# A change to a kernel

A Trainium2 kernel in Tile. Each change is traced through the code before it is run; then its result is given, and at the end why.

## The inputs

From the reference program:

~~~python
D_MODEL = 1024
BATCH = 1
SEQ = 1024
DEPTH = 2
HEAD_DIM = 64
SB_HEADS = 8
SB_WIDTH = SB_HEADS * HEAD_DIM
NSA_HEADS = 8
NSA_KV_HEADS = 2
NSA_GROUP = NSA_HEADS // NSA_KV_HEADS
NSA_WIDTH = NSA_HEADS * HEAD_DIM
NSA_KV_WIDTH = NSA_KV_HEADS * HEAD_DIM
CMP_LEN = 32
CMP_STRIDE = 16
CMP_HIDDEN = 128
SLC_BLOCK = 64
SLC_TOPK = 8
WINDOW = 256
Q_BLOCK = 128
ROPE_THETA = 10000.0
EPS = 1e-6
NEG = -1e30
FORCE = 1e4
IN_SIZES = (SB_WIDTH, SB_WIDTH, SB_WIDTH, SB_WIDTH,
            NSA_WIDTH, NSA_KV_WIDTH, NSA_KV_WIDTH, NSA_KV_WIDTH, NSA_KV_WIDTH, NSA_KV_WIDTH, NSA_KV_WIDTH,
            NSA_WIDTH, 3 * NSA_HEADS, D_MODEL, D_MODEL)
N_IN = sum(IN_SIZES)
kernel_name = "hybrid_stickbreaking_nsa_adaln"
_drawn_inputs = setup_inputs
def setup_inputs(seed: int = 0) -> dict:
    key = jax.random.key(seed)
    ks = jax.random.split(key, 24)
    L, D, d = DEPTH, D_MODEL, HEAD_DIM
    nrm = lambda k, shape, s: jax.random.normal(k, shape, jnp.float32) * s
    return {
        "x": nrm(ks[0], (BATCH, SEQ, D), 1.0),
        "c": nrm(ks[1], (BATCH, D), 1.0),
        "ada_w": nrm(ks[2], (L, D, 3 * D), 0.5 * D ** -0.5),
        "ada_b": nrm(ks[3], (L, 3 * D), 0.01),
        "norm_g": 1.0 + nrm(ks[4], (L, D), 0.02),
        "w_in": nrm(ks[5], (L, D, N_IN), D ** -0.5),
        "q_norm_g": 1.0 + nrm(ks[6], (L, d), 0.02),
        "kc_norm_g": 1.0 + nrm(ks[7], (L, d), 0.02),
        "ks_norm_g": 1.0 + nrm(ks[8], (L, d), 0.02),
        "kw_norm_g": 1.0 + nrm(ks[9], (L, d), 0.02),
        "cmp_pe_k": nrm(ks[10], (L, CMP_LEN, d), 0.1),
        "cmp_w1_k": nrm(ks[11], (L, CMP_LEN * d, CMP_HIDDEN), (CMP_LEN * d) ** -0.5),
        "cmp_w2_k": nrm(ks[12], (L, CMP_HIDDEN, d), CMP_HIDDEN ** -0.5),
        "cmp_pe_v": nrm(ks[13], (L, CMP_LEN, d), 0.1),
        "cmp_w1_v": nrm(ks[14], (L, CMP_LEN * d, CMP_HIDDEN), (CMP_LEN * d) ** -0.5),
        "cmp_w2_v": nrm(ks[15], (L, CMP_HIDDEN, d), CMP_HIDDEN ** -0.5),
        "w_proj_a": nrm(ks[16], (L, SB_WIDTH, D), SB_WIDTH ** -0.5),
        "w_proj_b": nrm(ks[17], (L, NSA_WIDTH, D), NSA_WIDTH ** -0.5),
        "w_out": nrm(ks[18], (L, D, D), D ** -0.5),
    }
def setup_inputs(seed=0):
    import zlib
    import numpy as np
    out = dict(_drawn_inputs(seed))
    spreads = {}
    factors = {'ada_b': 8.0,
     'norm_g': 8.0,
     'q_norm_g': 8.0,
     'kc_norm_g': 8.0,
     'ks_norm_g': 8.0,
     'kw_norm_g': 8.0,
     'cmp_pe_k': 8.0,
     'cmp_w1_k': 5.159,
     'cmp_w2_k': 4.986,
     'cmp_pe_v': 8.0}
    for name, (base, spread) in spreads.items():
        noise = np.random.default_rng([zlib.crc32(name.encode()), seed]).standard_normal(out[name].shape)
        drawn = base * np.exp(spread * noise) if base else spread * noise
        out[name] = __import__('jax').numpy.asarray(drawn.astype(out[name].dtype))
    for name, factor in factors.items():
        out[name] = (out[name] * factor).astype(out[name].dtype)
    return out
~~~

## The kernel

This version passes the check below. Parts that the changes do not touch are left out, as marked.

~~~python
import numpy as np
import concourse.bass as bass
from concourse import mybir
F32 = mybir.dt.float32
F32R = mybir.dt.float32r
BF16 = mybir.dt.bfloat16
I32 = mybir.dt.int32
AF = mybir.ActivationFunctionType
ALU = mybir.AluOpType
AX = mybir.AxisListType
PSUM = bass.MemoryType.PSUM
DRAM = bass.MemoryType.DRAM
P = 128
S = 1024
D = 1024
KD = D // P
NT = S // P
HD = 64
NEG = -1e30
# ... lines 20 to 25 left out
def make_consts():
    parts = []
    def put(name, a):
# ... lines 29 to 31 left out
        parts.append(a)
    p = np.arange(P)
    put("ident", np.eye(P))
# ... lines 35 to 39 left out
    put("b_mask", np.concatenate([np.where(k > q, 0.0, NEG), zero, zero, zero, causal], axis=1))
# ... lines 41 to 46 left out
    add = np.where(j > cur, NEG, 0.0)
    add = np.where((j == 0) | (j == cur - 1), 1e4, add)
    add = np.where(j == cur, 2e4, add)
    put("imp_keep", np.where((j > cur) | (j == 0) | (j == cur - 1) | (j == cur), 0.0, 1.0))
    put("imp_add", add)
# ... lines 52 to 56 left out
    pos = np.arange(S).reshape(NT, P).T
# ... lines 58 to 62 left out
    put("sin_c", s)
    return np.ascontiguousarray(np.concatenate(parts, axis=1))
CONSTS = make_consts()
NMASK = CONST_COLS["cos"][0]
class Trunk:
    def __init__(self, tc, I, O, depth=2, dbg=None):
        self.tc, self.nc, self.I, self.O, self.depth = tc, tc.nc, I, O, depth
        self.dbg = dbg or {}
        self.n = 0
        self.fill = []
# ... lines 73 to 79 stand in the diff
        self.tail = 0.15
        self.rpd = 7.0
        self.nh0 = 6.0
        self.nhd = 2.5
        self.lag = 3
        self.wbufs = 4
        self.rawb = 3
        self.wb = 6
        self.trb = 3
        self.scb = 2
        self.adb = 5
    def tl(self, pool, shape, dt, tag, **k):
        self.n += 1
        return pool.tile(list(shape), dt, tag=tag, name=f"{tag}_{self.n}", **k)
    def cst(self, name):
        a, b = CONST_COLS[name]
        return self.consts[:, a - 2 * P:b - 2 * P]
    def load_consts(self):
        nc = self.nc
        nc.sync.dma_start(self.consts, self.I["consts"][:, 2 * P:NMASK])
        strict = self.tl(self.stage, [P, 512], F32, "sz")[:, :P]
        nc.sync.dma_start(strict, self.I["consts"][:, P:2 * P])
        nc.vector.tensor_copy(self.identb, self.ident)
        nc.vector.tensor_copy(self.mask["m_strict"], strict)
        nc.vector.tensor_copy(self.mask["m_causal"], self.cst("b_mask")[:, 512:640])
    def split(self, src, hi, lo):
        nc = self.nc
        nc.scalar.copy(hi, src)
        nc.vector.tensor_tensor(lo, src, hi.bitcast(F32), ALU.subtract)
    def rsqrt(self, pool, ss, n, inv, tag, on_pool=False):
# ... lines 110 to 114 left out
        nc.vector.tensor_scalar(v, ss, inv, EPS, ALU.mult, ALU.add)
        nc.vector.tensor_scalar(yi, v.bitcast(I32), 1, None, ALU.logical_shift_right)
        nc.vector.tensor_scalar(yi, yi, -1, 0x5F3759DF, ALU.mult, ALU.add)
        y = yi.bitcast(F32)
        for _ in range(3):
            if on_pool:
                nc.gpsimd.tensor_tensor(t, y, y, ALU.mult)
                nc.gpsimd.tensor_tensor(t, t, v, ALU.mult)
                nc.gpsimd.tensor_scalar(t, t, -0.5, 1.5, ALU.mult, ALU.add)
                nc.gpsimd.tensor_tensor(y, y, t, ALU.mult)
            else:
                nc.vector.tensor_tensor(t, y, y, ALU.mult)
                nc.vector.scalar_tensor_tensor(t, t, -0.5, v, ALU.mult, ALU.mult)
                nc.vector.scalar_tensor_tensor(y, t, 1.5, y, ALU.add, ALU.mult)
# ... lines 129 to 142 left out
    def split_raw(self, raw):
        n = raw.shape[2]
        w = self.tl(self.wpool, [P, 2, 2, 280], F32R, "w", bufs=self.wb)
# ... lines 146 to 149 left out
    def mm3_gen(self, ps, pairs, cost):
        nc = self.nc
        n = len(pairs)
        for x, ((lh, ll), (rh, rl)) in enumerate(pairs):
# ... lines 154 to 163 left out
    def n_pairs(self, w, t, act, ncols):
        hi, lo = act[t // 4]
        sl = slice(t % 4 * P, t % 4 * P + P)
# ... lines 167 to 169 left out
        ps = self.tl(self.pproj, [P, 512], F32, "proj", bufs=2)
# ... lines 171 to 173 left out
        ps = self.tl(self.pproj, [P, 512], F32, "proj", bufs=2)[:, :ncols]
        self.run_gen(self.mm3_gen(ps, self.n_pairs(w, t, act, ncols), 0.000417 * ncols))
        return ps
    def n_units(self, w, ts, act, ncols):
        ps = [self.tl(self.pproj, [P, 512], F32, "proj", bufs=2)[:, :ncols] for _ in ts]
        gens = [self.mm3_gen(p, self.n_pairs(w, t, act, ncols), 0.000417 * ncols) for p, t in zip(ps, ts)]
        for g in gens:
            for _ in range(3 * KD - 3):
# ... lines 182 to 185 left out
    def tick(self, us):
        self.clock += us
        while self.later and self.later[0][0] <= self.clock:
            self.later.pop(0)[2]()
    def defer(self, us, f):
        self.seq += 1
        self.later.append((self.clock + us, self.seq, f))
# ... lines 193 to 208 left out
    def pump(self, us):
        self.debt += us
# ... lines 211 to 219 left out
    def drain_fill(self, kind=None):
        while any(kind in (None, k) for k, _ in self.fill):
            self.run_gen(self.fill.pop(0)[1])
        self.debt = 0.0
    def run_jobs(self, jobs):
        for n in range(len(jobs) + 1):
            B = jobs[n - 1][1] if n else []
            A = jobs[n][0] if n < len(jobs) else []
            us = jobs[n - 1][2] if n else self.start_us
            merged = []
            for x in range(max(len(A), len(B))):
                merged += A[x:x + 1] + B[x:x + 1]
            for f in merged:
                f()
                self.pump(us * (1 - self.tail) / len(merged))
            self.pump(us * self.tail)
    def run(self):
        tc, nc, I = self.tc, self.nc, self.I
        with tc.tile_pool(name="const", bufs=1) as cp, \
# ... lines 239 to 248 left out
            self.ident = self.tl(cp, [P, P], F32, "ident")
# ... lines 250 to 260 left out
            for l in range(self.depth):
                dst = self.O["out"] if l == self.depth - 1 else self.tl(self.dram, [S, D], F32, f"x{l + 1}")
                act = self.layer(l, act, xsrc, dst)
                xsrc = dst
    def vectors(self, pool, l):
# ... lines 266 to 272 left out
        pt = self.tl(self.ptr, [P, 512], F32, "tr", bufs=self.trb)
        nc.tensor.transpose(pt[:, 0:n], rows, self.ident[0:n, 0:n])
        cols = self.tl(pool, [P, 32], F32, "vcols")
        nc.vector.tensor_copy(cols[:, 0:n], pt[:, 0:n])
# ... lines 277 to 280 left out
    def mod_part(self, pool, l, part, sc, tag, steps):
        nc = self.nc
        acc = self.tl(pool, [P, D], F32, tag, bufs=1)
        def step(k):
# ... lines 285 to 288 left out
            else:
                nc.vector.scalar_tensor_tensor(acc, a, sc[:, k:k + 1], acc, ALU.mult, ALU.add)
        for k in range(KD):
            steps.append(lambda k=k: step(k))
        return acc
    def mod_cols(self, acc, pool=None, tag="proj", bufs=2, k0=0, k1=KD):
        ps = self.tl(pool or self.pproj, [P, 512], F32, tag, bufs=bufs)
        for k in range(k0, k1):
            self.nc.tensor.matmul(ps[:, k:k + 1], acc[:, k * P:(k + 1) * P], self.ones[:, 0:1], start=True, stop=True)
        return ps[:, 0:KD]
    def mod_ab(self, l, pool, steps):
        nc, I = self.nc, self.I
        sc = self.sc
        B = self.tl(self.lay, [P, KD], F32, "Bcol", bufs=2)
        A = self.tl(self.lay, [P, KD], F32, "Acol", bufs=2)
        ab, gn = self.vectors(pool, l)
        self.mods[l] = (A, B)
        def fin(part, ps):
            if part == 1:
                nc.vector.scalar_tensor_tensor(A, ps, 1.0, ab[:, 1], ALU.add, ALU.add)
                nc.vector.tensor_tensor(A, A, gn, ALU.mult)
            else:
                nc.vector.tensor_tensor(B, ps, ab[:, 0], ALU.add)
# ... lines 312 to 316 left out
    def mod_gate(self, l, pool, steps):
# ... lines 318 to 322 left out
        def rows():
            for h in range(2):
                ps = self.tl(self.pproj, [P, 512], F32, "proj", bufs=2)
                nc.tensor.matmul(ps, self.ones, acc[:, h * 512:(h + 1) * 512], start=True, stop=True)
                nc.vector.tensor_tensor(gate[:, h * 512:(h + 1) * 512], ps, gate[:, h * 512:(h + 1) * 512], ALU.add)
# ... lines 328 to 342 left out
        ps = self.tl(self.ptr, [P, 512], F32, "tr", bufs=self.trb)
# ... lines 344 to 346 left out
    def modulate(self, pool, src, a, b, hi, lo, bufs=2, on_scalar=False):
# ... lines 348 to 356 left out
    def norm_first(self):
        tc, nc, I = self.tc, self.nc, self.I
        rope = self.open_rope(0)
        with tc.tile_pool(name="norm0", bufs=1, reuse_waits="tile") as pool:
            A = self.tl(self.lay, [P, KD], F32, "Acol", bufs=2)
            B = self.tl(self.lay, [P, KD], F32, "Bcol", bufs=2)
# ... lines 363 to 376 left out
            def add(part, k0, k1):
# ... lines 378 to 469 left out
    def norm_half(self, l, pool, x4, half):
        nc = self.nc
        A, B = self.mods[l]
# ... lines 473 to 516 left out
    def rope_raw(self, pool, ps, rt, t, kinds, ss, tag, bufs):
# ... lines 518 to 526 left out
        for kd in range(kinds):
            h = slice(kd * per, (kd + 1) * per)
            A = rt[:, 0, t, kd:kd + 1].to_broadcast([P, per, HD])
            nc.vector.tensor_tensor(t2[:, h], x[:, h], A, ALU.mult)
            for o in range(2):
                B = rt[:, 1, t, kd:kd + 1, o * 32:o * 32 + 32].to_broadcast([P, per, 32])
# ... lines 533 to 537 left out
    def compress_in(self, ps, half, xs):
        st = self.pair()
# ... lines 540 to 562 left out
    def compress(self, pool, l, kv, xs, then):
# ... lines 564 to 567 left out
        nc.sync.dma_start(w2, I["cmp_w2_" + kv][l])
        pt = self.tl(self.ptr, [P, 512], F32, "tr", bufs=self.trb)
        nc.tensor.transpose(pt[:, 0:16], pe, self.ident[0:16, 0:16])
        pv = pt[:, 0:16].rearrange("p (n j) -> p j n", j=8)
        self.split(pv, xs[:, 0, :, 2, 0:2], xs[:, 1, :, 2, 0:2])
        def hidden():
            ws = self.take()
            ps = self.tl(self.pav, [P, 512], F32, "av", bufs=1)[:, 0:192]
            pairs = []
            for j in range(16):
                a, b = j // 4, j % 4
                c = (b % 2) * P
                pairs.append(((ws[a][:, 0, b // 2, c:c + P], ws[a][:, 1, b // 2, c:c + P]),
# ... lines 581 to 586 left out
            nc.vector.tensor_scalar(u, ps[:, 0:128], bias, None, ALU.add)
            nc.scalar.activation(sg, u, AF.Sigmoid)
            nc.vector.tensor_tensor(u, u, sg, ALU.mult)
            def out():
                po = self.tl(self.pav, [P, 512], F32, "av", bufs=1)[:, 0:64]
# ... lines 592 to 595 left out
    def early(self, l, act):
# ... lines 597 to 600 left out
        with tc.tile_pool(name=f"mod{l}", bufs=1, side="right", reuse_waits="tile") as mods:
            pool = early.__enter__()
            rtk, rtq, rtc = self.rope
            nc.gpsimd.memset(self.VCS.bitcast(F32), 0.0)
            w = None if self.first else self.take()
            xs = []
            for u in range(2):
# ... lines 608 to 610 left out
                xs.append(x)
# ... lines 612 to 615 left out
            def qk_unit(w, kinds, rt, row0):
                for th in range(2):
                    ss = self.tl(pool, [P, 16], F32, "rpss", bufs=2)
                    raw = []
                    for x in range(4):
                        t = th * 4 + x
                        ps = self.n_unit(w, t, act, 256)
                        raw.append(self.rope_raw(pool, ps, rt, t, kinds, ss[:, x * 4:x * 4 + 4], "rp", 6))
                    r = self.rsqrt(pool, ss, 16, 1.0 / HD, "rp")
                    for x in range(4):
                        nc.vector.tensor_tensor(raw[x], raw[x],
                                                r[:, x * 4:x * 4 + 4].unsqueeze(2).to_broadcast([P, 4, HD]), ALU.mult)
                    def store(raw=raw, th=th):
                        for tp in range(2):
                            pt = self.tl(self.ptr, [P, 512], F32, "tr", bufs=self.trb)
                            for pr in range(2):
                                for x in range(2):
                                    nc.tensor.transpose(
                                        pt[:, pr * 256 + x * P:pr * 256 + x * P + P],
                                        raw[tp * 2 + x][:, pr * 2:pr * 2 + 2].rearrange("p a b -> p (a b)"), self.ident)
                            st = self.pair()
                            self.split(pt, st[:, 0], st[:, 1])
                            c = (th * 2 + tp) * 256
                            for a in range(2):
                                r = row0 + a * P
                                nc.sync.dma_start(QK[:, r:r + P, c:c + 256].rearrange("l p t -> p l t"),
                                                  st[:, :, a * 256:a * 256 + 256].bitcast(F32))
# ... lines 643 to 645 left out
            def got_k(pk):
# ... lines 647 to 652 left out
                def store():
                    pt = self.tl(self.ptr, [P, 512], F32, "tr", bufs=self.trb)
                    nc.tensor.transpose(pt[:, 0:P], R.rearrange("p a b -> p (a b)"), self.ident)
                    self.split(pt[:, 0:P], self.KCS[:, 0], self.KCS[:, 1])
                self.defer(6.0, store)
            def got_v(pv):
                vv = self.tl(pool, [P, 2, HD], F32R, "vv")
                self.split(pv, vv[:, 0], vv[:, 1])
                for g in range(2):
                    for par in range(2):
                        nc.sync.dma_start(self.VCS[par * 64:par * 64 + 64, g, par, :].bitcast(F32),
# ... lines 664 to 666 left out
            for t in range(NT):
                ps = self.n_unit(w, t, act, 280)
                self.store_v(ps, t, 8)
                nc.scalar.activation(self.G[:, t, :], ps[:, 256:280], AF.Sigmoid)
# ... lines 671 to 675 left out
            for z in range(4):
# ... lines 677 to 682 left out
                for u in range(2):
                    for half in range(2):
                        ps = self.t_unit(w, u, half, act)
                        s = self.tl(self.stage, [P, 512], F32, "sz")
# ... lines 687 to 696 left out
                        self.z_store = nc.sync.dma_start(self.SZ[r0:r0 + P, half * 512:half * 512 + 512], s)
                if z == 0:
# ... lines 699 to 703 left out
                    self.kv, self.qs, self.qkv = {}, {}, {}
                    loads = self.nsa_first()
            for _ in loads:
# ... lines 707 to 710 left out
    def store_v(self, ps, t, h0):
# ... lines 712 to 715 left out
        nc.sync.dma_start(self.VD[t * P:(t + 1) * P, h0:h0 + 4, :], vt.bitcast(F32))
    def load_stack_k(self, pool, row, tag="kk"):
        nc = self.nc
        k = self.tl(pool, [P, 2, S], F32R, tag)
# ... lines 720 to 727 left out
    def scores(self, q, k, c0, c1, masks):
        nc = self.nc
        n = c1 - c0
        ps = self.tl(self.psc, [P, 512], F32, "sc", bufs=self.scb)[:, :n]
        nc.tensor.matmul(ps, q, k[:, 0, c0:c1], start=True, stop=False)
        nc.tensor.matmul(ps, q, k[:, 1, c0:c1], start=False, stop=not masks)
        for x, (c, m) in enumerate(masks):
# ... lines 735 to 737 left out
    def transposed(self, pool, blocks):
        nc = self.nc
        pt = self.tl(self.ptr, [P, 512], F32, "tr", bufs=self.trb)
        for x, b in enumerate(blocks):
            if b is not None:
                nc.tensor.transpose(pt[:, x * P:x * P + P], b, self.ident)
        hi = self.tl(pool, [P, 512], F32R, "wh", bufs=self.wbufs)
        lo = self.tl(pool, [P, 512], F32R, "wl", bufs=self.wbufs)
        live = [x for x, b in enumerate(blocks) if b is not None]
        runs = []
        for x in live:
            if runs and runs[-1][1] == x:
                runs[-1][1] = x + 1
            else:
                runs.append([x, x + 1])
        for a, b in runs:
            self.split(pt[:, a * P:b * P], hi[:, a * P:b * P], lo[:, a * P:b * P])
        return hi, lo
    def av(self, ps, items, first, last):
        nc = self.nc
        n = len(items)
        for x, (lhsT, hi, lo, (a, b), (c, d)) in enumerate(items):
            nc.tensor.matmul(ps[:, c:d], lhsT, hi[:, a:b], start=(first and x == 0), stop=False, skip_group_check=True)
            nc.tensor.matmul(ps[:, c:d], lhsT, lo[:, a:b], start=False, stop=(last and x == n - 1),
                             skip_group_check=True)
    def finish_pair(self, pool, o, row, m, gate_row):
        nc = self.nc
        sz = self.tl(pool, [P, 256], F32, "szl", bufs=1)
        nc.sync.dma_start(sz, self.SZ[gate_row:gate_row + P, m * 256:m * 256 + 256])
        nc.vector.tensor_tensor(o, o, sz, ALU.mult)
        nc.sync.dma_start(self.AD[row:row + P, m * 256:m * 256 + 256], o)
    def merge(self, pool, ps, o, par):
        nc = self.nc
        a = par * 64
        b = 64 - a
        t = self.tl(pool, [P, 256], F32, "mt", bufs=1)
        nc.scalar.copy(t[a:a + 64], ps[b:b + 64, 0:256])
        nc.vector.tensor_tensor(o[a:a + 64], ps[a:a + 64, 0:256], t[a:a + 64], ALU.add)
    def nsa_load_kv(self, g):
        if g < 2:
            pool = self.kvq_pool
            self.kv[g] = (self.load_stack_k(pool, 1536 + g * 64), self.load_stack_k(pool, 1664 + g * 64),
                          self.load_v(pool, 8 + g), self.load_v(pool, 10 + g))
    def nsa_first(self):
# ... lines 782 to 790 left out
        self.kv[0] = (ks, kw, vs, self.load_v(pool, 10))
        yield
    def nsa_load_q(self, n):
# ... lines 794 to 802 left out
        self.qs[n] = q
# ... lines 804 to 806 left out
    def sb_load(self, head):
# ... lines 808 to 811 left out
        q = self.tl(self.kvq_pool, [P, S], F32R, "q")
        for hl in range(2):
            self.nc.scalar.dma_start(q[hl * 64:hl * 64 + 64].bitcast(F32), self.QK[hl, head * 64:head * 64 + 64, :])
        self.qkv[head] = (q, k, v)
    def nsa(self, l):
        tc, nc = self.tc, self.nc
        with tc.tile_pool(name=f"nsa{l}", bufs=2, reuse_waits="tile") as pool:
            kv, qs, cmp = self.kv, self.qs, {}
            load_kv, load_q = self.nsa_load_kv, self.nsa_load_q
            def cmp_job(n):
                g, m = n // 4, n % 4
                st = {"sel": [None, None], "pg": [None, None]}
# ... lines 824 to 857 stand in the diff
        i = 2 * m + x
        nn = 8 * (i + 1)
        ps = self.tl(self.psc, [P, 512], F32, "sc", bufs=self.scb)[:, 0:8 * nn].rearrange("p (h l n) -> p h l n", h=4, l=2)
        for h in range(4):
            nc.tensor.matmul(ps[:, h], q[:, h, x * P:x * P + P], self.KCS[:, :, g * 64:g * 64 + nn],
                             start=True, stop=True)
        mk = self.cst("m_cmp")[:, 64 - 8 * i:64 - 8 * i + nn]
        s = self.tl(pool, [P, 4, nn], F32, "cs", bufs=1)
        mx = self.tl(pool, [P, 4], F32, "cmx")
        rs = self.tl(pool, [P, 4], F32, "crs")
        nc.vector.tensor_tensor(s, ps[:, :, 0], mk.unsqueeze(1).to_broadcast([P, 4, nn]), ALU.add)
        nc.vector.tensor_tensor(s, ps[:, :, 1], s, ALU.add)
        nc.vector.tensor_reduce(mx, s, AX.X, ALU.max)
        nc.vector.tensor_tensor(s, s, mx.unsqueeze(2).to_broadcast([P, 4, nn]), ALU.subtract)
        nc.scalar.activation(s, s, AF.Exp)
        nc.vector.tensor_reduce(rs, s, AX.X, ALU.add)
# ... lines 874 to 898 stand in the diff
    def nsa_select(self, pool, i, p, nn):
        nc = self.nc
        im = self.tl(pool, [P, 72], F32, "im", bufs=1)
        nc.gpsimd.memset(im, 0.0)
        nc.vector.tensor_reduce(im[:, 1:1 + nn], p.rearrange("p h n -> p n h"), AX.X, ALU.add)
        b = self.tl(pool, [P, 16], F32, "ib")
        nc.vector.tensor_reduce(b, im[:, 1:65].rearrange("p (j r) -> p j r", r=4), AX.X, ALU.add)
        nc.vector.tensor_tensor(b, b, im[:, 0:64:4], ALU.add)
        a = (i - 4) * 16
        nc.vector.tensor_tensor(b, b, self.cst("imp_keep")[:, a:a + 16], ALU.mult)
        nc.vector.tensor_tensor(b, b, self.cst("imp_add")[:, a:a + 16], ALU.add)
        top = self.tl(pool, [P, 8], F32, "itop")
        nc.vector.max(top, b)
        rep = self.tl(pool, [P, 16], F32, "irep")
        nc.vector.match_replace(rep, top, b, -2e30)
# ... lines 914 to 994 stand in the diff
            if a < m:
                stages.append((
                    lambda a=a: [es()[x][:, kt * P:kt * P + P] for kt in (2 * a, 2 * a + 1) for x in range(2)],
                    lambda a=a: [(v()[:, 2 * a, :], (0, 256), (0, 256)), (v()[:, 2 * a + 1, :], (256, 512), (0, 256))]))
            else:
                k = 2 * a * P
                stages.append((
                    lambda k=k: [es()[0][:, k:k + P], es()[1][:, k:k + P], es()[1][:, k + P:k + 2 * P]],
                    lambda a=a: [(v()[:, 2 * a, :], (0, 256), (0, 256)),
                                 (v()[:, 2 * a + 1, :], (256, 384), (128, 256))]))
        return stages
    def pipeline(self, pool, stages, ps, first):
        tr = {}
        n = len(stages)
        def t(a):
            tr[a] = self.transposed(pool, stages[a][0]())
        def c(a):
            hi, lo = tr.pop(a)
            self.av(ps(), [(v, hi, lo, r, o) for v, r, o in stages[a][1]()], first and a == 0, a == n - 1)
        out = []
        g = self.lag
        for a in range(n + g):
            if a < n:
                out.append(lambda a=a: t(a))
            if a >= g:
                out.append(lambda a=a: c(a - g))
        return out
    def sb(self, l):
        tc, nc = self.tc, self.nc
        with tc.tile_pool(name=f"sb{l}", bufs=2, reuse_waits="tile") as pool:
            qkv = self.qkv
            def job(head, m, st):
                hs = {}
                A, B = [], []
                for x in range(2):
                    A += self.sb_scores(pool, m, x, lambda: qkv[head], hs)
                def begin():
                    if m == 0:
                        self.sb_load(head + 1)
                    hs["ps"] = self.tl(self.pav, [P, 512], F32, "av", bufs=1)
                bursts = self.pipeline(pool, self.av_stages(pool, m, lambda: (hs["e", 0], hs["e", 1]),
                                                            lambda: qkv[head][2]), lambda: hs["ps"], True)
                B.append(lambda: (begin(), bursts[0]()))
                B += bursts[1:]
                def fin():
                    if head % 2 == 0:
                        st[m] = self.tl(pool, [P, 256], F32, f"o{m}", bufs=1)
                    self.merge(pool, hs["ps"], st[m], head % 2)
                    if head % 2 == 1:
                        self.finish_pair(pool, st[m], head // 2 * 128, m, 512 + head // 2 * 128)
                B.append(fin)
                return A, B, self.sb_us[m]
            jobs = []
            st = {}
            for head in range(8):
                for m in range(4):
                    jobs.append(job(head, m, st))
            self.run_jobs(jobs)
    def sb_scores(self, pool, m, x, qkv, hs):
        nc = self.nc
        i = 2 * m + x
        nk = (i + 1) * P
        def chunk(c0):
            q, k, _ = qkv()
            if c0 == 0:
                hs["e", x] = self.tl(pool, [P, S], F32, "E", bufs=4)
                hs["c", x] = self.tl(pool, [P, S + 8], F32, "C", bufs=3)
                nc.gpsimd.memset(hs["c", x][:, nk:nk + 1], 1.0)
            e, c = hs["e", x], hs["c", x]
            c1 = min(nk, c0 + 512)
            ps = self.scores(q[:, i * P:i * P + P], k, c0, c1, [(i * P, "m_strict")] if c1 == nk else [])
            nc.scalar.activation(c[:, c0:c1], ps, AF.Sigmoid, scale=-(HD ** -0.5))
            nc.scalar.activation(e[:, c0:c1], ps, AF.Sigmoid, scale=HD ** -0.5)
            if c1 == nk:
                rev = c[:, nk - 1::-1]
                nc.vector.tensor_tensor_scan(rev, rev, rev, 1.0, ALU.mult, ALU.bypass)
                nc.vector.tensor_tensor(e[:, 0:nk], e[:, 0:nk], c[:, 1:nk + 1], ALU.mult)
        return [lambda c0=c0: chunk(c0) for c0 in range(0, nk, 512)]
    def queue_projections(self, l, act):
        nc = self.nc
        def t_group(what, r0):
            w = self.take()
            for u in range(2):
                for half in range(2):
                    ps = self.tl(self.pproj, [P, 512], F32, "proj", bufs=2)
                    yield from self.mm3_gen(ps, self.t_pairs(w, u, half, act), 0.213)
                    r = slice(r0 + u * P, r0 + u * P + P)
                    c = slice(half * 512, half * 512 + 512)
# ... lines 1083 to 1086 left out
                    else:
                        s = self.tl(self.stage, [P, 512], F32, "sz")
                        nc.scalar.copy(s, ps)
                        nc.sync.dma_start(self.MD[r, c], s)
        def v_group(h0):
            w = self.take()
            for t in range(NT):
                ps = self.tl(self.pproj, [P, 512], F32, "proj", bufs=2)[:, 0:256]
                yield from self.mm3_gen(ps, self.n_pairs(w, t, act, 256), 0.107)
                self.store_v(ps, t, h0)
        for a in range(2):
            self.fill += [("sb", t_group("qk", 512 + a * 256)), ("sb", t_group("qk", a * 256)), ("sb", v_group(a * 4))]
        for a in range(8):
            self.fill.append(("gate", t_group("m", a * 256)))
    def plan_layer(self, l):
# ... lines 1102 to 1107 left out
        def kv(c0, gates):
            def f(kc):
                r = [(win[:, kc:kc + 2, c0:c0 + 512].rearrange("p k (s c) -> p k s c", c=256)[:, :, :, 0:128],
                      0, 256, 128)]
                if gates:
                    r.append((win[:, kc:kc + 2, NG:NG + 24], 256, 280, 0))
                return r
            return lambda: self.load_group(f, 280 if gates else 256)
# ... lines 1116 to 1123 left out
        p = [raw(KC) if l == 0 else cols(KC), kv(KS, False), kv(VS, True), lambda: self.w1_group(l, "k"), cols(NQ),
# ... lines 1125 to 1129 left out
        for _ in range(1 if l == self.depth - 1 else 2):
            p += [proj(c * 256) for c in range(4)] + [outp(c * 256) for c in range(4)]
        self.plan += p
    def output(self, l, xsrc, dst):
# ... lines 1134 to 1136 left out
        def load(half):
            hi, lo = ab[half]
            steps = []
            for k0, k1 in ((4, 8), (0, 3), (3, 4)):
                nc.gpsimd.dma_start(lo[:, k0:k1, :].bitcast(F32), self.AD[k0 * P:k1 * P, half * 512:half * 512 + 512]
                                    .rearrange("(k p) t -> p k t", p=P))
                steps += [lambda k=k: self.split(lo[:, k].bitcast(F32), hi[:, k], lo[:, k]) for k in range(k0, k1)]
# ... lines 1144 to 1149 left out
        with tc.tile_pool(name=f"out{l}", bufs=1, reuse_waits="tile") as pool:
            for halves in ([(0, 1)] if last else [(0,), (1,)]):
# ... lines 1152 to 1171 left out
                for c in range(4):
# ... lines 1173 to 1175 left out
                    for half in halves:
                        for t4 in range(4):
# ... lines 1178 to 1185 left out
                            done = nc.vector.tensor_tensor(o, r, xr, ALU.add)
# ... lines 1187 to 1190 left out
                if rope:
                    for _ in rope:
                        pass
                    rope = None
                if not last:
                    nxt.append(self.norm_half(l + 1, pool, x4, halves[0]))
            self.flush()
        return nxt
    def y_unit(self, pool, w, u, half, ab, r0, y, ku, steps):
        nc = self.nc
        t = []
        for x, ks in ((1, range(4, 8)), (0, range(0, 4))):
# ... lines 1203 to 1211 left out
            t.append(gt)
        nc.vector.tensor_tensor(t[0], t[0], t[1], ALU.add)
        self.split(t[0], y[0][:, ku], y[1][:, ku])
    def layer(self, l, act, xsrc, dst):
        self.QK = self.tl(self.dram, [2, 1792, S], F32, f"QK{l}")
        self.VD = self.tl(self.dram, [S, 12, P], F32, f"VD{l}")
        self.SZ = self.tl(self.dram, [1024, S], F32, f"SZ{l}")
        self.MD = self.tl(self.dram, [2048, S], F32, f"MD{l}")
        self.AD = self.tl(self.dram, [1024, S], F32, f"AD{l}")
        self.G = self.tl(self.lay, [P, NT, 24], F32, "G")
        self.KCS = self.tl(self.lay, [P, 2, P], F32R, "KCS")
        self.VCS = self.tl(self.lay, [P, 2, 2, P], F32R, "VCS")
# ... lines 1224 to 1229 left out
        return self.output(l, xsrc, dst)
_INS = ["x", "c", "ada_w", "ada_b", "norm_g", "w_in", "q_norm_g", "kc_norm_g", "ks_norm_g", "kw_norm_g",
        "cmp_pe_k", "cmp_w1_k", "cmp_w2_k", "cmp_pe_v", "cmp_w1_v", "cmp_w2_v", "w_proj_a", "w_proj_b", "w_out"]
def build(nc, arrays):
    import concourse.tile as tile
    aps = {k: nc.dram_tensor(f"in_{k}", a.shape, mybir.dt.from_np(a.dtype), kind="ExternalInput").ap()
           for k, a in arrays.items()}
    out = nc.dram_tensor("out_0", (S, D), F32, kind="ExternalOutput").ap()
    with tile.TileContext(nc) as tc:
        Trunk(tc, aps, {"out": out}, depth=arrays["w_in"].shape[0]).run()
# ... lines 1240 to 1246 stand in the diff
    build(nc, arrays)
    r = run_bass_kernel_spmd(nc, [{f"in_{k}": a for k, a in arrays.items()}], core_ids=[0])
    return r.results[0]["out_0"].reshape(1, S, D)
~~~

## The check

Each version is built for the chip and then run in the instruction-level simulator with its race detector on. The run must end, and the outputs must be finite and agree with the reference within bounds. A version can fail by a data race, a semaphore race, a deadlock, NaN or inf, wrong values, a read of memory that it has not written, or a refusal by the build. The simulator fills memory that was never written with NaN and refuses most reads of bytes that still belong to an earlier tile. Tile gives a tile its slot at its first write; tiles of one tag take their slots in the order in which the code first writes them, while other ready work may be reordered; a deadlock over slots is found when the kernel is built.

## Change 1, to the kernel above

~~~diff
--- before.py
+++ after.py
@@ -73,7 +73,7 @@
         self.debt = 0.0
         self.clock, self.seq, self.later = 0.0, 0, []
         self.plan, self.at, self.loaded = [], 0, {}
-        self.nsa_us = (1.97, 4.16, 5.85, 7.05)
+        self.nsa_us = (1.5, 2.4, 3.85, 4.5, 5.6, 6.1, 6.85, 7.3)
         self.sb_us = (1.34, 2.87, 4.77, 6.04)
         self.cmp_us = 1.48
         self.start_us = 3.0
@@ -824,34 +824,34 @@
                 cmp[n] = st
                 return ([lambda x=x: self.nsa_cmp(pool, g, m, x, qs[n], st) for x in range(2)],
                         [lambda: None] * 2 + [lambda: self.nsa_cmp_t(pool, st)], self.cmp_us)
-            def head_job(n, h, st):
+            def pair_job(n, hp, x, st):
                 g, m = n // 4, n % 4
                 hs = {}
                 A, B = [], []
-                if h == 0:
+                if hp == 0 and x == 0:
                     A.append(lambda: load_q(n + 1))
-                if m == 3 and h == 3:
+                if m == 3 and hp == 1 and x == 1:
                     A.append(lambda: load_kv(g + 1) if g == 0 else self.sb_first())
-                for x in range(2):
-                    A += self.nsa_scores(pool, g, m, h, x, lambda: qs[n], lambda: kv[g], cmp[n], hs)
-                B.append(lambda: self.nsa_scale(pool, g, m, h, hs, cmp[n]))
-                B += self.nsa_av(pool, g, m, h, lambda: kv[g], cmp[n], hs)
+                for r in range(2):
+                    A += self.nsa_scores(pool, g, m, hp * 2 + r, r, x, lambda: qs[n], lambda: kv[g], cmp[n], hs)
+                B.append(lambda: self.nsa_scale(pool, g, m, hp, x, hs))
+                B += self.nsa_av(pool, g, m, hp, x, lambda: kv[g], cmp[n], hs)
                 def fin():
-                    if h % 2 == 0:
-                        st["o"] = self.tl(pool, [P, 256], F32, "o")
-                    self.merge(pool, hs["ps"], st["o"], h % 2)
-                    if h % 2 == 1:
-                        hd = g * 4 + h - 1
-                        self.finish_pair(pool, st["o"], 512 + hd * 64, m, hd * 64)
+                    if x == 0:
+                        st["o"] = self.tl(pool, [64, 2, 256], F32, "o")
+                    self.nsa_merge(pool, hs["ps"], st["o"][:, :, x * P:x * P + P])
+                    if x == 1:
+                        self.nsa_finish(pool, st["o"], g * 4 + hp * 2, m)
                 B.append(fin)
-                return A, B, self.nsa_us[m]
+                return A, B, self.nsa_us[2 * m + x]
             jobs = [cmp_job(0)]
             for n in range(8):
-                st = {}
-                for h in range(4):
-                    if h == 2 and n + 1 < 8:
-                        jobs.append(cmp_job(n + 1))
-                    jobs.append(head_job(n, h, st))
+                for hp in range(2):
+                    st = {}
+                    for x in range(2):
+                        if hp == 1 and x == 0 and n + 1 < 8:
+                            jobs.append(cmp_job(n + 1))
+                        jobs.append(pair_job(n, hp, x, st))
             self.run_jobs(jobs)
     def nsa_cmp(self, pool, g, m, x, q, st):
         nc = self.nc
@@ -874,25 +874,29 @@
         nc.vector.reciprocal(rs, rs)
         if i == 0:
             nc.vector.tensor_tensor(s, s, self.cst("v_cmp").unsqueeze(1).to_broadcast([P, 4, 8]), ALU.mult)
-        pg = self.tl(pool, [P, 4, 64], F32, "cpg")
+        pg = self.tl(pool, [P, 2, 2, 64], F32, "cpg")
         if nn < 64:
-            nc.vector.memset(pg[:, :, nn:64], 0.0)
+            nc.vector.memset(pg[:, :, :, nn:64], 0.0)
+        pr = pg.rearrange("p r h n -> p h r n")[:, :, :, 0:nn]
+        sr = s.rearrange("p (h r) n -> p h r n", r=2)
+        def wide(f):
+            return f.rearrange("p (h r) -> p h r", r=2).unsqueeze(3).to_broadcast([P, 2, 2, nn])
         gates = self.G[:, i, g * 4:g * 4 + 4]
         if i >= 4:
             nc.vector.tensor_tensor(s, s, rs.unsqueeze(2).to_broadcast([P, 4, nn]), ALU.mult)
             st["sel"][x] = self.nsa_select(pool, i, s, nn)
-            nc.vector.tensor_tensor(pg[:, :, 0:nn], s, gates.unsqueeze(2).to_broadcast([P, 4, nn]), ALU.mult)
+            nc.vector.tensor_tensor(pr, sr, wide(gates), ALU.mult)
         else:
             gr = self.tl(pool, [P, 4], F32, "cgr")
             nc.vector.tensor_tensor(gr, rs, gates, ALU.mult)
-            nc.vector.tensor_tensor(pg[:, :, 0:nn], s, gr.unsqueeze(2).to_broadcast([P, 4, nn]), ALU.mult)
+            nc.vector.tensor_tensor(pr, sr, wide(gr), ALU.mult)
         st["pg"][x] = pg
     def nsa_cmp_t(self, pool, st):
         pt = self.tl(self.ptr, [P, 512], F32, "tr", bufs=self.trb)
         for x in range(2):
-            for hp in range(2):
-                self.nc.tensor.transpose(pt[:, hp * 256 + x * P:hp * 256 + x * P + P],
-                                         st["pg"][x][:, hp * 2:hp * 2 + 2].rearrange("p a b -> p (a b)"), self.ident)
+            for r in range(2):
+                self.nc.tensor.transpose(pt[:, x * 256 + r * P:x * 256 + r * P + P],
+                                         st["pg"][x][:, r].rearrange("p a b -> p (a b)"), self.ident)
         st["ch"] = self.tl(pool, [P, 512], F32R, "ch")
         st["cl"] = self.tl(pool, [P, 512], F32R, "cl")
         self.split(pt, st["ch"], st["cl"])
@@ -914,81 +918,92 @@
         nc.vector.tensor_tensor(rep, rep, b, ALU.is_equal)
         nc.vector.tensor_scalar(rep, rep, NEG, None, ALU.mult)
         return rep
-    def nsa_scores(self, pool, g, m, h, x, q, kv, cm, hs):
+    def nsa_scores(self, pool, g, m, h, r, x, q, kv, cm, hs):
         nc = self.nc
         i = 2 * m + x
         nk = (i + 1) * P
         k0 = max(0, i - 2) * P
         n = nk - k0
         def begin():
-            hs["e", x] = self.tl(pool, [P, S], F32, "E", bufs=4)
-            hs["w", x] = self.tl(pool, [P, 384], F32, "ew", bufs=4)
-            hs["mx", x] = self.tl(pool, [P, 3], F32, "mx", bufs=4)
-            if x == 0:
+            hs["e", r] = self.tl(pool, [P, S], F32, "E", bufs=4)
+            hs["w", r] = self.tl(pool, [P, 384], F32, "ew", bufs=4)
+            hs["mx", r] = self.tl(pool, [P, 3], F32, "mx", bufs=4)
+            if r == 0:
                 hs["rs"] = self.tl(pool, [P, 2, 2], F32, "rs")
             return q()[:, h, x * P:x * P + P]
         def row():
             qt = begin()
             ps = self.scores(qt, kv()[0], 0, nk, [])
-            nc.vector.tensor_tensor_reduce(hs["e", x][:, 0:nk], ps, self.cst("b_mask")[:, 640 - nk:640], -1.0, 3e38,
-                                           ALU.add, ALU.min, hs["mx", x][:, 1:2])
+            nc.vector.tensor_tensor_reduce(hs["e", r][:, 0:nk], ps, self.cst("b_mask")[:, 640 - nk:640], -1.0, 3e38,
+                                           ALU.add, ALU.min, hs["mx", r][:, 1:2])
         def half(c):
             qt = begin() if c == 0 else q()[:, h, x * P:x * P + P]
             c1 = min(nk, c * 512 + 512)
             b = c1 - c * 512
-            mx = hs["mx", x]
+            mx = hs["mx", r]
             ps = self.scores(qt, kv()[0], c * 512, c1, [(i * P, "m_causal")] if c == 1 else [])
             bias = cm["sel"][x][:, c * 8:c * 8 + b // 64].unsqueeze(2).to_broadcast([P, b // 64, 64])
             nc.vector.tensor_tensor_reduce(
-                hs["e", x][:, c * 512:c1].rearrange("p (a b) -> p a b", b=64),
+                hs["e", r][:, c * 512:c1].rearrange("p (a b) -> p a b", b=64),
                 ps.rearrange("p (a b) -> p a b", b=64), bias, -1.0,
                 3e38 if c == 0 else mx[:, 0:1], ALU.add, ALU.min, mx[:, c:c + 1])
         def win():
-            e, ew, mx, rs = hs["e", x], hs["w", x], hs["mx", x], hs["rs"]
+            e, ew, mx, rs = hs["e", r], hs["w", r], hs["mx", r], hs["rs"]
             ps = self.scores(q()[:, h, x * P:x * P + P], kv()[1], k0, nk, [])
             mask = self.cst("b_mask").rearrange("p (a b) -> p a b", b=P)
             nc.vector.tensor_tensor_reduce(
                 ew[:, 0:n].rearrange("p (a b) -> p a b", b=P), ps.rearrange("p (a b) -> p a b", b=P),
                 mask[:, 0:5:2] if n == 384 else mask[:, 5 - n // P:5], -1.0, 3e38, ALU.add, ALU.min, mx[:, 2:3])
             nc.scalar.activation(e[:, 0:nk], e[:, 0:nk], AF.Exp, bias=mx[:, 1:2], scale=-1.0,
-                                 accum_out=rs[:, 0, x:x + 1])
+                                 accum_out=rs[:, 0, r:r + 1])
             nc.scalar.activation(ew[:, 0:n], ew[:, 0:n], AF.Exp, bias=mx[:, 2:3], scale=-1.0,
-                                 accum_out=rs[:, 1, x:x + 1])
+                                 accum_out=rs[:, 1, r:r + 1])
         return ([row] if i < 4 else [lambda: half(0), lambda: half(1)]) + [win]
-    def nsa_scale(self, pool, g, m, h, hs, cm):
-        nc = self.nc
+    def nsa_scale(self, pool, g, m, hp, x, hs):
+        nc = self.nc
+        i = 2 * m + x
         f = self.tl(pool, [P, 2, 2], F32, "f")
         nc.vector.reciprocal(f, hs["rs"])
-        gates = self.G[:, 2 * m:2 * m + 2, :].rearrange("p i (b h) -> p b i h", h=8)[:, 1:3, :, g * 4 + h]
+        h0 = g * 4 + hp * 2
+        gates = self.G[:, i, :].rearrange("p (b h) -> p b h", h=8)[:, 1:3, h0:h0 + 2]
         nc.vector.tensor_tensor(f, f, gates, ALU.mult)
-        for x in range(2):
-            nk = (2 * m + x + 1) * P
-            n = min(nk, 384)
-            e, ew = hs["e", x], hs["w", x]
-            nc.vector.tensor_scalar(e[:, 0:nk], e[:, 0:nk], f[:, 0, x:x + 1], None, ALU.mult)
-            nc.scalar.mul(ew[:, 0:n], ew[:, 0:n], f[:, 1, x:x + 1])
+        nk = (i + 1) * P
+        n = min(nk, 384)
+        for r in range(2):
+            e, ew = hs["e", r], hs["w", r]
+            nc.vector.tensor_scalar(e[:, 0:nk], e[:, 0:nk], f[:, 0, r:r + 1], None, ALU.mult)
+            nc.scalar.mul(ew[:, 0:n], ew[:, 0:n], f[:, 1, r:r + 1])
         hs["ps"] = self.tl(self.pav, [P, 512], F32, "av", bufs=1)
-    def nsa_cmp_av(self, g, h, hs, cm):
-        c = (h // 2) * 256
-        self.av(hs["ps"], [(self.VCS[:, g, h % 2, :], cm["ch"], cm["cl"], (c, c + 256), (0, 256))], False, False)
-    def nsa_av(self, pool, g, m, h, kv, cm, hs):
-        stages = self.av_stages(pool, m, lambda: (hs["e", 0], hs["e", 1]), lambda: kv()[2])
-        def wb(kt, x):
-            i = 2 * m + x
-            k0 = max(0, i - 2)
-            return hs["w", x][:, (kt - k0) * P:(kt - k0) * P + P]
-        if m > 0:
-            a = 2 * m
-            stages.append((lambda: [wb(a - 1, 0), wb(a - 1, 1), wb(a, 0), wb(a, 1)],
-                           lambda: [(kv()[3][:, a - 1, :], (0, 256), (0, 256)), (kv()[3][:, a, :], (256, 512), (0, 256))]))
-            stages.append((lambda: [wb(a - 2, 0), wb(a + 1, 1)],
-                           lambda: [(kv()[3][:, a - 2, :], (0, 128), (0, 128)),
-                                    (kv()[3][:, a + 1, :], (128, 256), (128, 256))]))
-        else:
-            stages.append((lambda: [wb(0, 0), wb(0, 1), wb(1, 1)],
-                           lambda: [(kv()[3][:, 0, :], (0, 256), (0, 256)), (kv()[3][:, 1, :], (256, 384), (128, 256))]))
+    def nsa_cmp_av(self, g, hp, x, hs, cm):
+        c = x * 256
+        self.av(hs["ps"], [(self.VCS[:, g, hp, :], cm["ch"], cm["cl"], (c, c + 256), (0, 256))], False, False)
+    def nsa_av(self, pool, g, m, hp, x, kv, cm, hs):
+        i = 2 * m + x
+        k0 = max(0, i - 2)
+        units = [("e", 2, kt, kt) for kt in range(i + 1)] + [("w", 3, kt, kt - k0) for kt in range(k0, i + 1)]
+        stages = []
+        for a in range(0, len(units), 2):
+            us = units[a:a + 2]
+            stages.append((
+                lambda us=us: [hs[w, r][:, c * P:c * P + P] for w, _, _, c in us for r in range(2)],
+                lambda us=us: [(kv()[v][:, kt, :], (y * 256, y * 256 + 256), (0, 256))
+                               for y, (_, v, kt, _) in enumerate(us)]))
         bursts = self.pipeline(pool, stages, lambda: hs["ps"], True)
-        return bursts[:-1] + [lambda: (self.nsa_cmp_av(g, h, hs, cm), bursts[-1]())]
+        return bursts[:-1] + [lambda: (self.nsa_cmp_av(g, hp, x, hs, cm), bursts[-1]())]
+    def nsa_merge(self, pool, ps, o):
+        nc = self.nc
+        t = self.tl(pool, [64, 256], F32, "mt", bufs=1)
+        nc.scalar.copy(t, ps[64:128, 0:256])
+        nc.vector.tensor_tensor(o, ps[0:64, 0:256].rearrange("p (h t) -> p h t", h=2),
+                                t.rearrange("p (h t) -> p h t", h=2), ALU.add)
+    def nsa_finish(self, pool, o, hd, m):
+        nc = self.nc
+        sz = self.tl(pool, [64, 2, 256], F32, "szl", bufs=1)
+        c = slice(m * 256, m * 256 + 256)
+        r = hd * 64
+        nc.sync.dma_start(sz, self.SZ[r:r + P, c].rearrange("(h d) t -> d h t", d=64))
+        nc.vector.tensor_tensor(o, o, sz, ALU.mult)
+        nc.sync.dma_start(self.AD[512 + r:512 + r + P, c].rearrange("(h d) t -> d h t", d=64), o)
     def av_stages(self, pool, m, es, v):
         stages = []
         for a in range(m + 1):
@@ -1240,7 +1255,7 @@
 def kernel(**inputs):
     import concourse.bacc as bacc
     from concourse.bass_utils import run_bass_kernel_spmd
-    nc = bacc.Bacc("TRN2", target_bir_lowering=False, num_devices=1)
+    nc = bacc.Bacc("TRN2", target_bir_lowering=False, num_devices=1, dynamic_dma_scratch_size=8192)
     arrays = {k: np.ascontiguousarray(inputs[k]) for k in _INS}
     arrays["x"] = arrays["x"].reshape(S, D)
     arrays["consts"] = CONSTS
~~~

### Trace

1. Hunks in order.
 - `nsa_us` becomes eight numbers, indexed `2 * m + x`; these are pump budgets.
 - `pair_job(n, hp, x, st)` replaces `head_job`: two heads of one query tile instead of two query tiles of one head. Tag "o" becomes [64,2,256].
 - `nsa_cmp`: "cpg" becomes [P,2,2,64] in (r, hp, n) order.
 - `nsa_cmp_t`: columns become x*256 + r*128.
 - `nsa_scores`: keys `x` become `r` for E, ew, mx and rs.
 - `nsa_scale`: gates for one tile and two heads.
 - `nsa_cmp_av`, `nsa_av`: new columns of ch/cl and a new stage list from `units`.
 - `nsa_merge`, `nsa_finish`: new; tags "mt" [64,256], "szl" [64,2,256]; DMAs from SZ and to AD.
 - Bacc gets `dynamic_dma_scratch_size=8192`.

2. Compressed layout. Is head hp*2+r put where it is read? `sr = s.rearrange("p (h r) n -> p h r n", r=2)` and `pr` is pg permuted to (h, r, n), so pg[:, r, hp, :] holds head hp*2+r. Both views are [P,2,2,nn], and `wide` gives the same shape. The transpose of `st["pg"][x][:, r]` is [P,128], whose rows become hp*64+n, at columns x*256+r*128. `VCS` was filled at rows par*64 under index par after a zero memset, so `VCS[:, g, hp, :]` keeps only the rows of hp. Columns c = x*256..+256 are r=0 then r=1 of tile x. The mapping is consistent, and the memset of `pg[:, :, :, nn:64]` covers the remainder.

3. Scores and scale. `hs["rs"]` is allocated at r==0, and its four elements [b, r] are written by four `accum_out` before `reciprocal`. `G[:, i, :]` as (3,8), sliced `1:3, h0:h0+2`, is [P,2,2] in (b, r), the shape of f. `f[:, 0, r:r+1]` scales e and `f[:, 1, r:r+1]` scales ew. Selection is `cm["sel"][x]`, the tile's own. Each job still takes two E, two ew and two mx out of 4 slots.

4. Could "irep" (two slots) deadlock? cmp_job(n+1) precedes pair_job(n,1,0), whose scores still read `sel` of n. The new `rep` waits for them, but cs, im and the "sc" bank of the cmp job are released by operations that do not depend on rep. `pr` multiplies s, not rep. The scores can therefore run ahead, and in the old job order too scores after cmp_job(n+1) still read `sel` of n. No cycle appears.

5. Stage list of `nsa_av` by hand.
 - i=7: e units kt 0..7 and w units kt 5..7 (c 0..2) make 11, so 6 stages, the last with one unit; `transposed` gets two blocks and splits columns 0..256, and the item reads (0,256).
 - i=3: 4+3=7 units, 4 stages.
 - i=1: 2+2=4 units, 2 stages.
 - i=0: e kt 0 and w kt 0, 2 units, 1 stage.
 Blocks are ordered unit then r, so unit y sits at y*256 with r at +128. The destination (0,256) is [r, query], which agrees with step 2.

6. What does `pipeline` return for one stage? With n=1 and g=lag=3, `for a in range(4)`: a=0 appends t(0), a=1 and a=2 append nothing, a=3 appends c(0). So bursts = [t(0), c(0)]. c(0) calls `self.av(..., first and a == 0, a == n - 1)`, with first=True and last=True.
 `nsa_av` then returns `bursts[:-1] + [lambda: (self.nsa_cmp_av(...), bursts[-1]())]`. The tuple evaluates the compressed matmuls first, with `False, False`, then c(0), whose first matmul has start=True over `ps[:, 0:256]`.
 For i=0 the order in the bank is: compressed hi (start=False), compressed lo (start=False), e hi with start=True, e lo, w hi, w lo.

7. Does the start discard the compressed part? The Trainium skill's PSUM page says a matmul with `first_mm` clears the written bits over the bank and quadrants it writes and overwrites its output elements. It covers all 256 columns on 128 partitions, so the compressed product is lost. MATMULs complete in program order per the TensorE page, so no schedule restores it. Both write the same tile, and `skip_group_check=True` lets the sequence through.
 Did the earlier code meet this? At m=0 `av_stages` gave one stage and the window a second, so n=2, bursts[-1] was c(1) without start, and the compressed part fell between. The smallest case is new: tile i=0 has one stage only.

8. Is the lost part zero? At i=0, nn=8, `v_cmp` masks rows without a visible block; a block of 32 keys ending at key 31 or later is visible to queries from 31 on. For those rows p is a softmax sum of 1 times a sigmoid gate, and VCS holds the compressed values. The loss is a full attention branch for roughly 97 of the first 128 queries, all 8 heads, in both layers; later layers carry it on. That is far above rounding.

9. Could another failure be met first? The compressed matmul without start lands on the fresh "av" tile, slot shared with `compress` and the previous pair. Where old bits are set it adds to old finite sums, elsewhere it overwrites; the result is then replaced by start=True. A strict simulator could call that addition a read of an earlier tile's bytes. The Trainium skill does not say how such a check treats it; the matmul names ps only as output. On a chip a NaN would be overwritten as well.

10. Merge and finish. V hi/lo halves lie on output partitions 0..63 and 64..127; `nsa_merge` copies 64:128 to t on 0:64 and adds, with one PSUM input. The o slice [64,2,128] matches. x=0 writes columns 0..128, x=1 writes 128..256, then `nsa_finish` reads SZ rows r..r+128 as (d, h, t), and writes AD rows 512+r in the same order. It is consistent with the old `gate_row` and `row`.

11. Space: "o" grows 1 KiB times 2, "szl" 1 KiB; the scratch shrinks by 8 KiB. Growth is covered. Whether the Pool queue's descriptors fit the halved ring rests on the builder; the visible gpsimd DMAs are moderate (4 row groups over 128 partitions).

12. Weighing: the certain fault is step 6, on every schedule: the compressed branch of query tile 0 is erased by the later start=True. The possible earlier one is a refusal of the stale accumulation in step 9, less likely. The forecast is finite outputs that disagree with the reference.

Verdict before the run: it gives wrong values (chance of passing: 5 in 100).

### Result

The version read memory that it had not written, or went out of bounds.

~~~text
RuntimeError: Attempt to read data for psum tensor av_524_3155 (id: 106) accessed memory that's potentially conflicting with
  - av_332_2020 (line 93, 
~~~

## Trying a fix

Steps 6 and 9 found it: for query tile 0, `nsa_cmp_av` accumulates first into the fresh tile, likely `av_524_3155`, over bytes of `av_332_2020` (line 93 belongs to that older tile; the message is cut). Tile 0 needs two stages, so that a starting product comes first.

~~~diff
--- before.py
+++ after.py
@@ -983,6 +983,7 @@
         units = [("e", 2, kt, kt) for kt in range(i + 1)] + [("w", 3, kt, kt - k0) for kt in range(k0, i + 1)]
         stages = []
-        for a in range(0, len(units), 2):
-            us = units[a:a + 2]
+        step = 2 if i else 1
+        for a in range(0, len(units), step):
+            us = units[a:a + step]
             stages.append((
                 lambda us=us: [hs[w, r][:, c * P:c * P + P] for w, _, _, c in us for r in range(2)],
~~~

At i=0 the two units now make two stages: the selected product starts all 256 columns, the compressed product adds, and the window product ends the group. Every other tile already has at least two stages. Tile 0 takes one more "tr" tile and one more pair of "wh" and "wl", within their rotating slots and the lag. What remains is a fault in the new head-pair layout or the smaller scratch that the early stop hid; steps 2, 3 and 10 hold. Chance of passing: 88 in 100.

The patched version passed the check.

The pass confirms the order for tile 0 and the regrouped heads together; it proves neither the smaller scratch nor any other hunk alone, and the patched version was not run on a chip. The patch cures the fault. It gives up the joint transpose and split of tile 0's two units. `nsa_cmp_av` could instead open the bank at `i == 0`, with the pipeline's first product then not starting.

## Why change 1 failed

The deciding rule is that the first matmul issued into a new "av" tile must be the one with `start=True`, because nothing here sets the tile to zero first. By the Trainium skill's PSUM page, a matmul without `first_mm` adds wherever a written bit is still set, so it takes in what the bank holds. Before the change, m = 0 had one stage from `av_stages` and one for the window, so the opening product always came before the compressed one.

A chip would be harmed (not run). By the same page, a later `first_mm` clears the bits and overwrites, so the compressed branch of query tile 0 would be lost without an error.

The trace in hindsight. Steps 6 to 8 found the faulty order. Step 9 raised the reported failure and step 12 wrongly ranked it "less likely". Step 7 says that `skip_group_check=True` "lets the sequence through"; the run refused the sequence all the same, as a conflicting read. The check's text says that most reads of bytes that still belong to an earlier tile are refused, and the message shows that the simulator applies this to a PSUM tensor. An accumulating matmul reads its destination, although `ps` is named only as output. With "av" at `bufs=1`, every tile after the first takes the slot of an earlier one. The refusal comes at the instruction itself, before any output can be compared, so it is reported and not the wrong values that the verdict named.

Step 8 speaks of "roughly 97 of the first 128 queries" from blocks ending at key 31; that fits `CMP_LEN = 32`, but the contents of `v_cmp` are not printed. Step 4's "No cycle appears" is borne out by the patched version, which keeps that job order.

To carry over. When a change alters the order or the grouping of the matmuls of a PSUM accumulation, trace the smallest trip and check that the first matmul issued into the new tile is the one with `start=True`, unless the tile is set to zero first and no matmul into it starts. If an accumulating matmul comes first into an unwritten tile that takes an earlier tile's slot, this checker can refuse it as a read of the earlier tile's bytes before any wrong value is compared.
